# A change to a kernel

A Trainium2 kernel in raw Bass. Each change is traced through the code before it is run; then its result is given, and at the end why.

## The inputs

From the reference program:

~~~python
D_MODEL = 1024
BATCH = 1
SEQ = 512
DEPTH = 2
GRID_W = 64
CTX_LEN = 256
N_AB = (DEPTH + 1) // 2
N_C = DEPTH // 2
A_HEADS = 8
A_KV_HEADS = 2
A_HEAD_DIM = 64
A_WIDTH = A_HEADS * A_HEAD_DIM
A_KV_WIDTH = A_KV_HEADS * A_HEAD_DIM
WINDOW = 128
Q_BLOCK = WINDOW
ROPE_BASE = 10000.0
B_WIDTH = D_MODEL // 2
CONV_W = 3
AB_IN_WIDTH = 2 * A_WIDTH + 2 * A_KV_WIDTH + 4 * B_WIDTH
AB_OUT_WIDTH = A_WIDTH + B_WIDTH
C_HEADS = 8
C_KEY_DIM = 128
C_VAL_DIM = D_MODEL // C_HEADS
C_F_WIDTH = C_HEADS * C_KEY_DIM
C_I_WIDTH = C_HEADS * C_VAL_DIM
C_IN_WIDTH = 3 * C_F_WIDTH + 2 * C_I_WIDTH
CHUNK = 32
DEEPNORM_ALPHA = (2 * DEPTH) ** 0.25
DEEPNORM_BETA = (8 * DEPTH) ** -0.25
LN_EPS = 1e-5
RMS_EPS = 1e-6
N_EVEN = (DEPTH + 1) // 2
N_ODD = DEPTH // 2
HEAD_DIM = 64
ATT_HEADS = D_MODEL // (2 * HEAD_DIM)
ATT_WIDTH = ATT_HEADS * HEAD_DIM
ROPE_DIM = HEAD_DIM // 4
ROPE_THETA = 500000.0
DILATED_BRANCHES = ((128, 1), (512, 4), (2048, 16))
ATT_BLOCK = 128
NEG_INF = -1e30
def setup_inputs(seed=0):
    out = dict(first_inputs(seed))
    for name, value in second_inputs(seed + 1).items():
        if name != "x":
            out[name + "_2"] = value
    return out
def setup_inputs(seed=0):
    import zlib
    import numpy as np
    out = dict(_drawn_inputs(seed))
    spreads = {}
    factors = {'ctx': 3.771,
     'sink_ab': 64.0,
     'gnorm_c': 6.724,
     's5_a_re_2': 200.0,
     'rg_conv_b_2': 3.287,
     'rg_b_r_2': 62.602,
     'rg_b_i_2': 26.327,
     's5_a_im_2': 30.32,
     's5_log_dt_2': 36.08,
     's5_b_re_2': 42.248,
     's5_b_im_2': 40.176,
     's5_c_re_2': 41.632,
     's5_c_im_2': 40.872}
    for name, (base, spread) in spreads.items():
        noise = np.random.default_rng([zlib.crc32(name.encode()), seed]).standard_normal(out[name].shape)
        drawn = base * np.exp(spread * noise) if base else spread * noise
        out[name] = __import__('jax').numpy.asarray(drawn.astype(out[name].dtype))
    for name, factor in factors.items():
        out[name] = (out[name] * factor).astype(out[name].dtype)
    return out
~~~

## The kernel

This version passes the check below. Parts that the changes do not touch are left out, as marked.

~~~python
from contextlib import ExitStack
import numpy as np
import concourse.bass as bass
from concourse import mybir
F32 = mybir.dt.float32
U32 = mybir.dt.uint32
I32 = mybir.dt.int32
ALU = mybir.AluOpType
ACT = mybir.ActivationFunctionType
AX = mybir.AxisListType
P = 128
D = 1024
KD = D // P
L = 512
LC = 256
TL = L // P
TC = LC // P
LT = L + LC
HEADS = 8
# ... lines 20 to 27 left out
WC = 256
WSLOTS = 3
HH = 2
# ... lines 31 to 99 left out
def program(nc, a, out, stop=99):
    lay, tw = table_layout()
    ctx = ExitStack()
    with ctx:
        sems = {}
        def sem(name):
            if name not in sems:
                sems[name] = ctx.enter_context(nc.semaphore(name))
            return sems[name]
# ... lines 109 to 115 left out
        def view(at, *dims, name="part"):
            made_views[0] += 1
            t = nc.alloc_sbuf_tensor_at(f"{name}{made_views[0]}", [P, *dims], F32, offset=base + 4 * at)
            return t[(slice(None),) * (1 + len(dims))]
# ... lines 120 to 124 left out
        VEC = view(take_words(256), 256, name="vectors")
        MOD = view(take_words(96), 2, 24, 2, name="mods")
        SC = view(take_words(16), KD, 2, name="silu_cond")
        SM = view(take_words(512), 512, name="small")
# ... lines 129 to 135 left out
        HT = view(ht_at, KD, LT, name="acts")
# ... lines 137 to 170 left out
        HZ, HT_, HK, HP = hg
# ... lines 172 to 185 left out
        STEPS = [(hb, d) for hb in range(HEADS // HH) for d in range(2)]
        products = {}
        def c_slots(st):
            hb, d = STEPS[st]
            units = [("z", st + 1, part) for part in range(3)] if st + 1 < len(STEPS) else []
# ... lines 191 to 292 left out
            return sem("products_filled"), products[unit] + 1
        def product_emptied(unit):
            return sem("products_emptied"), products[unit] + 1
# ... lines 296 to 302 left out
        V_C, V_CC, V_BADA, V_CONV, V_NPRE, V_NFFN = 0, 8, 16, 64, 76, 92
# ... lines 304 to 358 left out
        NT_ATT = {"A": TL + TC, "E": TL}
# ... lines 360 to 366 left out
        def _(pe):
# ... lines 368 to 419 left out
            def split_f(name, pieces, eng, ctx_on, xh, xl, by="a", ready=None):
                hi, lo = split_chunk(name, pieces, by=by)
                for part, t0, n in ((".lat", 0, L), (".ctx", L, LC))[:2 if ctx_on else 1]:
                    ps = take(name + part, eng)
                    for m in range(2):
                        ms, o = slice(m * P, (m + 1) * P), ps[:, m * n:(m + 1) * n]
# ... lines 426 to 433 left out
            def split_t(name, wt, c0, tiles, eng, yh, yl, w_hi=W_HI, ready=None):
                hi, lo = split_chunk(name, cols(wt, c0), KD, w_hi)
                for gi, g in enumerate([g for g in (range(0, 4), range(4, 6)) if g.start < tiles]):
                    ps = take(f"{name}.t{gi}", eng)
                    for j, t in enumerate(g):
                        o, ts = ps[:, j * WC:(j + 1) * WC], slice(t * P, (t + 1) * P)
# ... lines 440 to 582 left out
            def y_product(o, t, hi, lo):
                ts = slice(t * P, (t + 1) * P)
# ... lines 585 to 600 left out
            def between(unit):
# ... lines 602 to 615 left out
                ms = slice(m * P, (m + 1) * P)
# ... lines 617 to 658 left out
                    pe.wait_ge(sem("products_emptied"), n - 1)
# ... lines 660 to 675 left out
                last.then_inc(sem("products_filled"), 1)
                if part == C_PARTS[kind] - 1:
                    released.append((sem("products_filled"), n + 1))
            def levels(st, i):
                d = STEPS[st][1]
                pe.wait_ge(sem("hg_w"), 7 * st + i + 1)
# ... lines 682 to 701 left out
            for st, (hb, d) in enumerate(STEPS):
                b, q = st % 2, hb % 2
                K_, Q_, I_ = HK[b], HQ[q], HI[q]
# ... lines 705 to 709 left out
                pe.wait_ge(sem("hg_k"), st + 1)
                pe.wait_ge(*product_emptied(("q", hb, 1)))
# ... lines 712 to 718 left out
                for part, chs in enumerate((seq[0:4], seq[4:5])):
                    ps = take(f"kt{st}.{part}", "a")
                    for j, ch in enumerate(chs):
                        for h in range(HH):
                            o = (HH * j + h) * P
                            last = pe.transpose(ps[:, o:o + P], HZ[b][:, h, ch * P:(ch + 1) * P], IDENT)
# ... lines 725 to 729 left out
                pe.wait_ge(*product_emptied(("i", hb, 2)))
# ... lines 731 to 746 left out
                for j in range(2, 6):
                    for h in range(HH):
                        o = seq[j] * WC + h * P
                        last = pe.matmul(ps[:, o:o + P], HT_[b][:, h, seq[j] * P:(seq[j] + 1) * P], HS[:, j - 1, h, :],
# ... lines 751 to 886 left out
            def ffn(l, n):
# ... lines 888 to 892 left out
                for what, half, c in ffn_steps():
# ... lines 894 to 904 left out
                    for ci, kt in enumerate(DOWN[half]):
# ... lines 906 to 908 left out
                        for t in range(TL):
                            o = pair[t // 2][:, t % 2 * 512:(t % 2 + 1) * 512]
                            ts = slice(t * P, (t + 1) * P)
# ... lines 912 to 945 left out
            for c in range(4):
                hi, lo = split_chunk(f"om{c}", cols(a["od_w_out_2"][0], c * WC))
                ps = take(f"om{c}.t0", "a")
                for k in range(KD):
                    if c == 0:
                        pe.wait_ge(sem("rg_out_lo"), k + 1)
                    for t in range(TL):
                        o, ts = ps[:, t * WC:(t + 1) * WC], slice(t * P, (t + 1) * P)
# ... lines 954 to 982 left out
        def _(act):
            ch_ = Chain(act, "act_chain")
            link = ch_.link
            def pair(label, dst, c, ctx_, func=ACT.Copy):
                n, t0 = (LC, L) if ctx_ else (L, 0)
                act.wait_ge(*fill_of(label))
                act.activation(dst[:, 2 * c:2 * c + 2, t0:t0 + n], bank(label)[:, 0:2 * n].rearrange("p (m t) -> p m t", m=2),
                               func).then_inc(emptied["a"], 1)
            def hi_upto(name):
                while made["a"] <= split_no[name]:
# ... lines 993 to 1000 left out
                    act.activation(w_hi[:, 0:kt, :], WR[:, slot, 0:kt, :], ACT.Copy).then_inc(done, 1)
            def bcast_row(dst, src):
                return act.dma_start(dst, src.partition_broadcast(P))
# ... lines 1004 to 1011 left out
            for t in range(6):
                act.wait_ge(*fill_of(f"h0.{t}"))
                act.activation(HT[:, :, t * P:(t + 1) * P], bank(f"h0.{t}")[:, :].rearrange("p (k c) -> p k c", k=KD),
                               ACT.Copy).then_inc(emptied["a"], 1)
            def mod_row_copy(l, j):
# ... lines 1017 to 1019 left out
                act.activation(MR[0:2, j % 2, :], bank(f"mr{l}.{j}")[0:2, 0:WC], ACT.Copy).then_inc(emptied["a"], 1)
            def mod_columns(l, j):
                act.wait_ge(*fill_of(f"mod{l}.{j}"))
                for m in range(2):
                    g = 24 * l + 2 * j + m
                    ins = act.activation(MOD[:, l, 2 * j + m, :], bank(f"mod{l}.{j}")[:, 2 * m:2 * m + 2], ACT.Identity,
                                         bias=VEC[:, V_BADA + g:V_BADA + g + 1])
# ... lines 1027 to 1033 left out
            def gate_tables():
                for j in range(2):
                    act.wait_ge(*fill_of(f"gate0.{j}"))
                    ps = bank(f"gate0.{j}")
                    act.activation(GT[:, j, :], ps[:, :], ACT.Copy).then_inc(emptied["a"], 1)
# ... lines 1039 to 1042 left out
            for i in range(2 * KD):
                t0, t1 = ((0, L), (L, LT))[i // KD]
                act.wait_ge(sem("h0_made"), i + 1)
                act.activation(H_HI[:, i % KD, t0:t1], HT[:, i % KD, t0:t1], ACT.Copy).then_inc(sem("h_hi"), 1)
# ... lines 1047 to 1067 left out
            act.activation(AVT[:, :, :], ring[units["vtok"][0] % 3][:, 0:6 * P].rearrange("p (t c) -> p t c", t=6), ACT.Copy).then_inc(emptied["a"], 1)
# ... lines 1069 to 1071 left out
            def attention(kind, PB, PT, scale, sink, between, fill=None):
                n = NT_ATT[kind] * HEADS
                for what, i in att_events(n, FILLS[kind]):
# ... lines 1075 to 1077 left out
                    elif what == "scores":
# ... lines 1079 to 1088 left out
                        ins = act.activation(PB[:, i % 2, 0:nb * P], ps[:, 0:nb * P], ACT.Exp,
                                             bias=SM[:, col:col + 1], scale=scale,
                                             accum_out=SM[:, col + 8:col + 9])
                        ins.then_inc(emptied["a"], 1)
                        if h == HEADS - 1 and sink:
                            act.wait_ge(sem(f"{kind}_sinkarg"), qt + 1)
                            s0 = 64 + 8 * (qt % 2)
                            act.activation(SM[:, s0:s0 + 8], SM[:, s0:s0 + 8], ACT.Exp).then_inc(sem(f"{kind}_sink"), 1)
                    elif what == "turn" and i % 2 == 0:
# ... lines 1098 to 1102 left out
                        act.activation(PT[:, i % 2, 0:nb * P], ps[:, 0:nb * P], ACT.Copy).then_inc(emptied["a"], 1)
            def y_hi(qt):
                ts = slice(qt * P, (qt + 1) * P)
                act.wait_ge(sem("conv"), 8)
                act.wait_ge(*read_of(f"Ao{qt}"))
                act.activation(Y_HI[:, :, ts], AY[:, :, ts], ACT.Copy).then_inc(sem("y_hi"), 1)
            names = [f"{nm}{c}" for nm, _ in AB_BETWEEN for c in range(2)]
            def woven(unit):
                if unit[0] == "mod":
                    if unit[1]:
                        mod_columns(1, unit[1] - 1)
                    mod_row_copy(1, unit[1])
                    if unit[1] == MOD_FIRST - 1:
                        hi_upto("y0.0")
                elif unit[0] == "y":
                    if unit[1:] == (0, 0):
                        mod_columns(1, MOD_FIRST - 1)
                    if unit[2] == 0:
                        hi_upto(f"y0.{unit[1] + 1}" if unit[1] < 3 else "yc0.0")
                elif unit[2:] == (0, 0) and unit[:2] != ("cg", 1):
                    hi_upto(names[names.index(f"{unit[0]}{unit[1]}") + 1])
            attention("A", APB, APT, 0.125, True, lambda i: y_hi(i - 36) if 36 <= i < 40 else None, woven)
            for qt in range(4, 6):
                y_hi(qt)
            for unit in Y_AFTER:
                woven(unit)
            hi_upto("yc0.3")
            def ln_root(k, t0, t1):
                act.wait_ge(sem("ln_var"), k)
                act.activation(SM[:, 96 + t0:96 + t1], SM[:, 96 + t0:96 + t1], ACT.Sqrt).then_inc(sem("ln_root"), 1)
            ln_root(1, 0, 4)
            ln_root(2, 4, 6)
            mod_run(1, MOD_FIRST, 12)
            for t in (1, 3, 5):
                act.wait_ge(*fill_of(f"h1.{t}"))
                j = 0 if t < TL else 1
                for k in range(KD):
                    ins = act.activation(HT[:, k, t * P:(t + 1) * P], bank(f"h1.{t}")[:, k * P:(k + 1) * P], ACT.Identity,
                                         bias=MOD[:, 1, k, j:j + 1], scale=MOD[:, 1, 8 + k, j:j + 1])
                ins.then_inc(emptied["a"], 1)
            if stop <= 1:
                return
            bcast_row(GN, a["gnorm_c"][0]).then_inc(sem("gn_in"), 16)
            act.wait_ge(*fill_of("gate1.0"))
            ps = bank("gate1.0")
            act.activation(GT[:, 0, :], ps[:, :], ACT.Copy).then_inc(emptied["a"], 1)
            def take_product(unit):
                kind, k, part = unit
                act.wait_ge(*product_filled(unit))
                ps = product_bank(unit)
                two = ps[:, :].rearrange("p (t c) -> p t c", t=2)
                if kind == "z" and part < 2:
                    ins = act.activation(HZ[k % 2][:, part, 0:L], ps[:, 0:L], ACT.Copy)
                elif kind == "z":
                    ins = act.activation(HZ[k % 2][:, :, L:LT], two, ACT.Copy)
                elif kind == "q":
                    ins = act.activation(HQ[k % 2][:, part, :], ps[:, 0:L], ACT.Silu)
                elif kind == "i":
                    ins = act.activation(HI[k % 2][:, 2 * part:2 * part + 2, :], two, ACT.Copy)
                else:
                    ins = act.activation(CG[:, 2 * part:2 * part + 2, k * WC:(k + 1) * WC], two, ACT.Silu)
                ins.then_inc(sem("products_emptied"), 1)
            DEC = [SM[:, 128 + 12 * b:140 + 12 * b] for b in range(2)]
            def log1p_exp(st):
                t = HT_[st % 2]
# ... lines 1168 to 1192 stand in the diff
            level_exp(0)
            level_exp(1)
            for st, (hb, d) in enumerate(STEPS):
                more = st + 1 < len(STEPS)
                slots = c_slots(st)
                def between(i):
                    if slots[i]:
                        take_product(slots[i])
                if st:
                    act.wait_ge(*fill_of(f"su{st - 1}.1"))
                for part, n in enumerate((4 * HH, HH)):
                    act.wait_ge(*fill_of(f"kt{st}.{part}"))
                    act.activation(HKT[part][:, :, :], bank(f"kt{st}.{part}")[:, 0:n * P].rearrange("p (h c) -> p h c", h=n),
                                   ACT.Copy).then_inc(emptied["a"], 1)
                level_exp(7 * st + 2)
                between(0)
                level_exp(7 * st + 3)
                between(1)
# ... lines 1211 to 1221 stand in the diff
                    state_factors(st + 1)
                between(5)
                if more:
                    level_exp(7 * st + 7)
                    level_exp(7 * st + 8)
                between(6)
                between(7)
            act.wait_ge(sem("c_ms"), 1)
            act.activation(SM[:, 160:192], SM[:, 160:192], ACT.Sqrt).then_inc(sem("c_root"), 1)
            act.dma_start(SM[32:48, 240:242], a["s5_log_dt_2"][0].rearrange("(j g) -> j g", g=2)).then_inc(sem("s5_dt_in"), 16)
            act.dma_start(SROW[0:16, :], a["s5_a_re_2"][0].rearrange("(j g) p -> j (g p)", g=2)).then_inc(sem("s5_rows_in"), 16)
            act.dma_start(SROW[16:32, :], a["s5_a_im_2"][0].rearrange("(j g) p -> j (g p)", g=2)).then_inc(sem("s5_rows_in"), 16)
            for s in range(CH):
                act.dma_start(SROW[48:64, 32 * s:32 * s + 32], a["s5_d_2"][0].rearrange("(j g) c -> j (g c)", g=2)).then_inc(sem("s5_rows_in"), 16)
            for k, nm in enumerate(("re", "im")):
                act.dma_start(SCRAW[k], a[f"s5_c_{nm}_2"][0].rearrange("(i g) c p -> (g c) i p", i=4)).then_inc(sem("s5_c_in"), 16)
                act.dma_start(SBRAW[k], a[f"s5_b_{nm}_2"][0].rearrange("(j g) p c -> (g p) j c", g=2)).then_inc(sem("s5_b_in"), 16)
            bcast_row(BC[:, 0, :], a["ln_g"][1]).then_inc(sem("bc_in"), 16)
            bcast_row(BC[:, 1, :], a["ln_b"][1]).then_inc(sem("bc_in"), 16)
            hi_upto("y1.1")
            for t in range(4):
                act.wait_ge(*fill_of(f"cy{t}"))
                ps = bank(f"cy{t}")
                ts = slice(t * P, (t + 1) * P)
                act.activation(HT[:, :, ts], ps[:, :].rearrange("p (k c) -> p k c", k=KD), ACT.Copy).then_inc(emptied["a"], 1)
                act.wait_ge(*read_of(f"cy{t}"))
                act.activation(C_HI[:, :, ts], HT[:, :, ts], ACT.Copy).then_inc(sem("cy_hi"), 1)
            pr = lambda k: SPR[:, k, :]
            act.wait_ge(*read_of("s5rows"))
            act.activation(pr(2), pr(2), ACT.Exp).then_inc(sem("s5_dt"), 1)
            act.wait_ge(sem("s5_ang"), 1)
            act.activation(pr(5), pr(3), ACT.Exp)
            act.activation(pr(2), pr(3), ACT.Exp, scale=float(CH))
            act.activation(pr(6), pr(6), ACT.Sin)
            act.activation(pr(7), pr(7), ACT.Sin).then_inc(sem("s5_sc"), 1)
            hi_upto("y1.3")
            ln_root(3, 0, 4)
            if stop <= 2:
                return
            def row_stats(name, at, ready=None, lo=0, hi=D, col=200):
                src, junk = at
                for t in range(TL):
                    if ready:
                        act.wait_ge(sem(ready), t + 1)
                    ins = act.activation(junk[:, t, lo:hi], src[:, t, lo:hi], ACT.Square, accum_out=SM[:, col + t:col + t + 1])
                ins.then_inc(sem(name), 1)
            def root(name, n):
                act.wait_ge(sem(name + "_ms"), n)
                act.activation(SM[:, 200:204], SM[:, 200:204], ACT.Sqrt).then_inc(sem(name + "_root"), 1)
            def pre_norm(n, ready, dst):
                row_stats("rms_sum", (X, dst), ready)
                root("rms", 2 * n - 1)
                act.wait_ge(sem("rms_inv"), 2 * n - 1)
                for t in range(TL):
                    act.activation(dst[:, t, :], X[:, t, :], ACT.Copy, scale=SM[:, 200 + t:201 + t]).then_inc(sem("xn_ready"), 1)
            def post_norm(n, name, dst, junk, ahead):
                for c in range(4):
                    act.wait_ge(*fill_of(f"{name}{c}.t0"))
                    ps = bank(f"{name}{c}.t0")
                    ins = act.activation(dst[:, :, c * WC:(c + 1) * WC], ps[:, :].rearrange("p (t c) -> p t c", t=4), ACT.Copy)
# ... lines 1282 to 1284 left out
                    if c >= 2:
                        act.wait_ge(*read_of(f"{name}{c}.t0"))
                        row_stats("rms_part" if c == 2 else "rms_sum", (dst, junk), None, 3 * WC * (c - 2), WC * (c + 1), 204 if c == 2 else 200)
# ... lines 1288 to 1291 left out
            def s5_weights(k):
                act.wait_ge(*fill_of(f"sw{k}1"))
                act.activation(SWT[k][:, 8:16, :], bank(f"sw{k}1")[:, :].rearrange("p (j c) -> p j c", j=8),
                               ACT.Copy).then_inc(emptied["a"], 1)
# ... lines 1296 to 1300 left out
            for c in range(2):
                act.wait_ge(*fill_of(f"eu{c}"))
                act.activation(U_TOK[:, 8 * c:8 * c + 8, :, :].rearrange("p j s c -> p s j c"),
                               bank(f"eu{c}")[:, :].rearrange("p (s j c) -> p s j c", s=CH, j=8), ACT.Copy).then_inc(emptied["a"], 1)
            for k in range(2):
                s5_weights(k)
            for k in range(2):
                act.activation(SBR4[k][:, :, :, :], SBB[k].unsqueeze(2).to_broadcast([P, PAIRS, CH, SC_]),
                               ACT.Copy).then_inc(sem("s5_rep"), 1)
# ... lines 1310 to 1316 left out
            for c in range(2):
                act.wait_ge(*fill_of(f"ev{c}.t0"))
                ps = bank(f"ev{c}.t0")
                act.activation(EV[:, :, c * WC:(c + 1) * WC], ps[:, :].rearrange("p (t c) -> p t c", t=4), ACT.Copy).then_inc(emptied["a"], 1)
# ... lines 1321 to 1323 left out
            def glu(unit):
                c = unit[1]
                act.wait_ge(*fill_of(f"glu{c}"))
                act.activation(EU[:, 2 * c:2 * c + 2, :], bank(f"glu{c}")[:, :].rearrange("p (m t) -> p m t", m=2),
                               ACT.Sigmoid).then_inc(emptied["a"], 1)
# ... lines 1329 to 1332 left out
            for t in range(TL):
                ts = slice(t * P, (t + 1) * P)
                act.wait_ge(*read_of(f"Eo{t}"))
                act.activation(E_HI[:, :, ts], EY[:, :, ts], ACT.Copy).then_inc(sem("ey_hi"), 1)
# ... lines 1337 to 1339 left out
            def x_hi_parts(index):
                for t in range(TL):
                    ts = slice(t * P, (t + 1) * P)
                    act.wait_ge(*read_of(f"n{index + 2}.{t}"))
                    act.activation(X_HI[:, :, ts], NT[:, :, ts], ACT.Copy).then_inc(sem("x_hi"), 1)
            def ffn(l, n, ready):
                pre_norm(n, ready, FX)
                x_hi_parts(2 * l)
                for step, (what, half, c) in enumerate(ffn_steps()):
                    if what == "pair":
# ... lines 1350 to 1356 left out
                        act.activation(F_HI[c - HALVES[half][0]][:, :, :], FSG[:, q % 2], ACT.Copy).then_inc(sem("f_hi"), 1)
                    else:
                        if half == 0:
                            for g in range(2):
                                act.wait_ge(*fill_of(f"fm{l}0{c}.{g}"))
                                act.activation(FX[:, 2 * g:2 * g + 2, c * 512:(c + 1) * 512],
                                               bank(f"fm{l}0{c}.{g}")[:, :].rearrange("p (t c) -> p t c", t=2), ACT.Copy).then_inc(emptied["a"], 1)
# ... lines 1364 to 1376 left out
            link(act.activation(SM[:, 216:224], SM[:, 216:224], ACT.Exp, scale=-1.0))
            act.activation(SM[:, 216:224], SM[:, 216:224], ACT.Ln, bias=ONES[:, 0:1]).then_inc(sem("lam_ln"), 1)
            pair("rz0.lat", RZG, 0, 0, ACT.Gelu_apprx_tanh)
            for nm, dst, v0 in (("r", RA, V_BR), ("i", RGI, V_BI)):
                for h in range(4):
                    act.wait_ge(*fill_of(f"rg{nm}{h}"))
                    ps = bank(f"rg{nm}{h}")
                    for m in range(2):
                        t = 2 * h + m
                        last = act.activation(dst[:, t, :], ps[:, m * L:(m + 1) * L], ACT.Sigmoid, bias=VEC[:, v0 + t:v0 + t + 1])
# ... lines 1387 to 1392 left out
            for t in range(8):
                link(act.activation(RTH[:, t, :], RA[:, t, :], ACT.Tanh, scale=SM[:, 224 + t:225 + t]))
                act.activation(RA[:, t, :], RA[:, t, :], ACT.Exp, scale=SM[:, 232 + t:233 + t]).then_inc(sem("rg_a"), 1)
# ... lines 1396 to 1404 left out
            for t in range(8):
                act.wait_ge(sem("rg_out"), t + 1)
                act.activation(R_HI[:, t, :], RM[:, t, :], ACT.Copy).then_inc(sem("rg_out_hi"), 1)
# ... lines 1408 to 1412 left out
        def _(dve):
            ch_ = Chain(dve, "dve_chain")
            link = ch_.link
            def gate_diag(l, n):
                for j in range(n):
                    if j:
                        dve.wait_ge(*fill_of(f"gate{l}.{j - 1}"))
                    dve.tensor_tensor(DG[:, :, :], IDENT.unsqueeze(1).to_broadcast([P, KD, P]),
                                      MOD[:, l, 16:24, j].unsqueeze(2).to_broadcast([P, KD, P]),
# ... lines 1422 to 1431 left out
            def join_part(label, c, t0, nt, tmp):
                dve.wait_ge(*fill_of(label))
                gate = GT[:, 0 if t0 < TL else 1, c * WC:(c + 1) * WC].unsqueeze(1).to_broadcast([P, nt, WC])
# ... lines 1435 to 1439 left out
            def join_gated(name, tiles, tmp, between):
                for c in range(4):
                    for g, t0, nt in ((0, 0, 4), (1, 4, 2)):
# ... lines 1443 to 1446 left out
                        gate = GT[:, g, c * WC:(c + 1) * WC].unsqueeze(1).to_broadcast([P, nt, WC])
# ... lines 1448 to 1453 left out
            def layer_norm(k, name, t0, t1, bc_count, between=None):
# ... lines 1455 to 1465 left out
                for t in range(t0, t1):
                    link(dve.scalar_tensor_tensor(out=X[:, t, :], in0=X[:, t, :], scalar=SM[:, 104 + 2 * t:105 + 2 * t],
                                                  in1=BC[:, 0, :], op0=ALU.subtract, op1=ALU.mult))
# ... lines 1469 to 1499 left out
            cosb = lambda n: tab("cos_ax").unsqueeze(1).to_broadcast([P, n, L])
            sinb = lambda n: tab("sin_ax").unsqueeze(1).to_broadcast([P, n, L])
# ... lines 1502 to 1563 left out
            def attention(kind, PT, OT, scale, sink, finish, between, fill=None):
                n = NT_ATT[kind] * HEADS
                for what, i in att_events(n, FILLS[kind]):
# ... lines 1567 to 1569 left out
                    elif what == "scores":
# ... lines 1571 to 1584 left out
                        ins = dve.tensor_scalar(SM[:, col:col + 1], SM[:, 80:81], -scale,
# ... lines 1586 to 1599 left out
                    elif what == "finish":
# ... lines 1601 to 1614 left out
                        dve.tensor_tensor(OT[:, qt % 2, :].rearrange("p (h c) -> p h c", h=HEADS),
                                          obank[qt % 2][:, :].rearrange("p (h c) -> p h c", h=HEADS),
                                          SM[:, 82:90].unsqueeze(2).to_broadcast([P, HEADS, DH]),
# ... lines 1618 to 1637 left out
            DEC = [SM[:, 128 + 12 * b:140 + 12 * b].rearrange("p (h c) -> p h c", h=HH) for b in range(2)]
            PL = [SM[:, 352 + 12 * b:364 + 12 * b].rearrange("p (h c) -> p h c", h=HH) for b in range(2)]
            def abs_z(st):
                z = HZ[st % 2]
                dve.wait_ge(*product_emptied(("z", st, 2)))
                dve.scalar_tensor_tensor(out=HT_[st % 2][:, :, :], in0=z[:, :, :], scalar=-1.0, in1=z[:, :, :],
                                         op0=ALU.mult, op1=ALU.max).then_inc(sem("hg_abs"), 1)
            def log_f_and_sums(st):
                b = st % 2
                dve.wait_ge(sem("hg_ln"), st + 1)
                dve.scalar_tensor_tensor(out=HT_[b][:, :, :], in0=HZ[b][:, :, :], scalar=0.0, in1=HT_[b][:, :, :],
                                         op0=ALU.min, op1=ALU.subtract).then_inc(sem("hg_lf"), 1)
                dve.wait_ge(sem("hg_lf"), st + 1)
                for h in range(HH):
                    dve.tensor_tensor_scan(HP[b][:, h, 0:L], tab("chunk"), HT_[b][:, h, 0:L], 0.0, ALU.mult, ALU.add)
                    last = dve.tensor_tensor_scan(HP[b][:, h, L:LT], tab("chunk", 0, LC), HT_[b][:, h, L:LT], 0.0, ALU.mult, ALU.add)
                link(last)
                link(dve.tensor_copy(PL[b], HP[b][:, :, :].rearrange("p h (c t) -> p h c t", t=P)[:, :, :, P - 1]))
                dve.tensor_copy(DEC[b], PL[b]).then_inc(sem("hg_sums"), 1)
            def state_operands(st):
                b, q = st % 2, STEPS[st][0] % 2
                dve.wait_ge(sem("hg_k"), st + 1)
                dve.wait_ge(sem("hg_exps"), st + 1)
                dve.tensor_tensor(HZ[b][:, :, :], HZ[b][:, :, :], HK[b][:, :, :], ALU.mult).then_inc(sem("hg_ks"), 1)
                dve.wait_ge(*product_emptied(("q", STEPS[st][0], 1)))
                dve.tensor_tensor(HT_[b][:, :, 0:L], HT_[b][:, :, 0:L], HQ[q][:, :, :], ALU.mult).then_inc(sem("hg_qi"), 1)
            def level_operand(g):
                st, li = divmod(g, 7)
                hb, d = STEPS[st]
                dve.wait_ge(sem("hg_wexp"), g + 1)
                w4 = HW[g % 2][:, :, :].rearrange("p g (b s h) -> p g b s h", s=2, h=LEVELS[li])
                for side in range(2):
                    f = (HK[st % 2] if side == d else HQ[hb % 2])[:, :, 0:L]
                    f4 = f.rearrange("p g (b s h) -> p g b s h", s=2, h=LEVELS[li])
                    last = dve.tensor_tensor(w4[:, :, :, side, :], w4[:, :, :, side, :], f4[:, :, :, side, :], ALU.mult)
                last.then_inc(sem("hg_w"), 1)
            def diagonal(st):
                hb, d = STEPS[st]
                dve.wait_ge(*fill_of(f"dg{st}"))
                src = bank(f"dg{st}")[:, :].rearrange("p (j c) -> p j c", j=TL * HH)
                idb = IDENT.unsqueeze(1).to_broadcast([P, TL * HH, P])
# ... lines 1679 to 1686 left out
            def level_scores(st, i):
                hb, d = STEPS[st]
# ... lines 1689 to 1692 left out
                m = m.rearrange("p (b h) -> p b h", h=h2).unsqueeze(1).to_broadcast([P, TL * HH, nb, h2])
# ... lines 1694 to 1697 left out
            def states(st):
                b, seq = st % 2, hg_seq(STEPS[st][1])
                for part, js in enumerate((range(0, 4), range(4, 5))):
# ... lines 1701 to 1703 left out
                    for j in js:
# ... lines 1705 to 1708 left out
                        for h in range(HH):
                            ins = dve.scalar_tensor_tensor(out=HS[:, j, h, :], in0=HS[:, j - 1, h, :], scalar=DEC[b][:, h, seq[j]:seq[j] + 1],
# ... lines 1711 to 1716 left out
            def across(st):
                hb, d = STEPS[st]
# ... lines 1719 to 1738 left out
            for st, (hb, d) in enumerate(STEPS):
                more = st + 1 < len(STEPS)
# ... lines 1741 to 1752 left out
                if more:
# ... lines 1754 to 1756 left out
                if more:
# ... lines 1758 to 1762 left out
                if more:
# ... lines 1764 to 1770 left out
            dve.wait_ge(*product_emptied(("g", 3, 1)))
            g3 = lambda t: CG[:, t, :].rearrange("p (h c) -> p h c", h=HEADS)
            for t in range(TL):
                last = dve.tensor_tensor(g3(t), g3(t), GN.unsqueeze(1).to_broadcast([P, HEADS, P]), ALU.mult)
# ... lines 1775 to 1777 left out
            for t in range(TL):
                link(dve.tensor_tensor(o3(t), o3(t), MS[:, t, :].unsqueeze(2).to_broadcast([P, HEADS, P]), ALU.mult))
# ... lines 1780 to 1783 left out
            def sine_args(ang, s_, c_, tmp, ready):
# ... lines 1785 to 1791 left out
                link(dve.tensor_tensor(c_, c_, tmp, ALU.subtract))
# ... lines 1793 to 1798 left out
            sub = lambda o, x, y: link(dve.tensor_tensor(o, x, y, ALU.subtract))
# ... lines 1800 to 1833 left out
            def s5_inputs():
                dve.wait_ge(sem("s5_b_in"), 32)
                wr, wi = (pr(k).unsqueeze(2).to_broadcast([P, 16, 16]) for k in (11, 12))
# ... lines 1837 to 1847 left out
            dve.tensor_copy(SROW[32:48, :].rearrange("j (g p) -> j g p", g=2),
                            SM[32:48, 240:242].unsqueeze(2).to_broadcast([16, 2, DH])).then_inc(sem("s5_dt_rows"), 1)
# ... lines 1850 to 1869 left out
            def pre_norm(n, v0):
                inv_rms(2 * n - 1)
                for t in range(TL):
                    dve.wait_ge(*fill_of(f"n{n}.{t}"))
                    ps = bank(f"n{n}.{t}")
                    dve.tensor_tensor(HT[:, :, t * P:(t + 1) * P], ps[:, :].rearrange("p (k c) -> p k c", k=KD),
                                           VEC[:, v0:v0 + 8].unsqueeze(2).to_broadcast([P, KD, P]), ALU.mult).then_inc(emptied["v"], 1)
            def weighted(src, G, b, c):
                cs = slice(c * WC, (c + 1) * WC)
                link(dve.tensor_tensor(G[:, :, cs], src[:, :, cs], BC[:, b, cs].unsqueeze(1).to_broadcast([P, TL, WC]), ALU.mult))
# ... lines 1880 to 1898 left out
            def s5_readout():
                dve.wait_ge(sem("s5_h"), 1)
                ar, ai = (pr(k).unsqueeze(2).to_broadcast([P, PAIRS, SC_]) for k in (9, 10))
                for j in range(CH):
# ... lines 1903 to 1908 left out
                    ins = dve.tensor_tensor(im1, im1, ST4, ALU.subtract)
# ... lines 1910 to 1913 left out
            def s5_skips():
                for s in range(CH):
                    q = slice(32 * s, 32 * s + 32)
                    last = dve.tensor_tensor(SDG[q], IDENT[q, q].unsqueeze(1).to_broadcast([32, PAIRS, SC_]),
                                             SD[q].unsqueeze(2).to_broadcast([32, PAIRS, SC_]), ALU.mult)
# ... lines 1919 to 1921 left out
            def s5_turned(label, dst):
                dve.wait_ge(*fill_of(label))
                dve.tensor_copy(dst, bank(label)[:, :].rearrange("p (j c) -> p j c", j=8)).then_inc(emptied["v"], 1)
            def s5_kernel(u):
                dve.wait_ge(*fill_of(f"sk{u}"))
                ps = bank(f"sk{u}")
                for s in range(CH):
                    q = slice(32 * s, 32 * s + 32)
                    dst = HT[q, 4 * u:4 * u + 4, L:LT].rearrange("p k (h n) -> p k h n", h=2)
                    src = ps[q, :].rearrange("p (k h n) -> p k h n", k=4, h=2)
                    if s < CH - 1:
                        dve.tensor_copy(dst[:, :, :, 32 * s + 32:P], src[:, :, :, 32:P - 32 * s])
                    last = dve.tensor_tensor(dst[:, :, :, 32 * s:32 * s + 32], src[:, :, :, 0:32],
                                             SDG[q, 8 * u:8 * u + 8, :].rearrange("p (k h) c -> p k h c", h=2), ALU.add)
                last.then_inc(emptied["v"], 1)
            def s5_step(st):
# ... lines 1938 to 1953 left out
                link(dve.tensor_tensor(bi, bi, SP2, ALU.subtract))
                for j in range(4):
                    rho = pr(2)[:, 4 * st + j:4 * st + j + 1].to_broadcast([P, n])
# ... lines 1957 to 1970 left out
                dve.tensor_tensor(hr, hr, SP1[:, :, 0:n], ALU.subtract)
                dve.tensor_tensor(hi, hi, SP2[:, :, 0:n], ALU.add).then_inc(sem("s5_h"), 1)
            def s5_powers():
                ar, ai = (pr(k).unsqueeze(2).to_broadcast([P, PAIRS, SC_]) for k in (9, 10))
# ... lines 1975 to 1977 left out
                for s in range(CH - 2, -1, -1):
# ... lines 1979 to 1983 left out
                    dve.tensor_tensor(re1, re1, SDG, ALU.subtract)
# ... lines 1985 to 2002 left out
            cosb = lambda n: COSP.unsqueeze(1).to_broadcast([P, n, L])
            sinb = lambda n: SINP.unsqueeze(1).to_broadcast([P, n, L])
# ... lines 2005 to 2042 left out
            def split_norm(n, v0):
                inv_rms(2 * n - 1)
                for t in range(TL):
                    ts = slice(t * P, (t + 1) * P)
                    dve.wait_ge(*fill_of(f"n{n}.{t}"))
                    dve.tensor_tensor(NT[:, :, ts], bank(f"n{n}.{t}")[:, :].rearrange("p (k c) -> p k c", k=KD),
                                      VEC[:, v0:v0 + 8].unsqueeze(2).to_broadcast([P, KD, P]), ALU.mult).then_inc(emptied["v"], 1)
# ... lines 2050 to 2082 left out
                        dve.tensor_tensor(o, o, bank(f"fm{l}1{c}.{g}")[:, :].rearrange("p (t c) -> p t c", t=2), ALU.add).then_inc(emptied["v"], 1)
                    hi_upto(names[at + 1])
                    dve.wait_ge(*read_of(f"fm{l}1{c}.1"))
                    for x in range(2):
                        weighted(FX, FG, 1, 2 * c + x)
                post_norm(n, FG)
            ffn(0, 2, 96)
            if stop <= 4:
                return
            lam, sp = VEC[:, V_LAM:V_LAM + 8], SM[:, 216:224]
            dve.scalar_tensor_tensor(out=sp, in0=lam, scalar=-1.0, in1=lam, op0=ALU.mult, op1=ALU.max).then_inc(sem("lam_abs"), 1)
            hi_upto("rx0")
            split_norm(3, V_NPRE + 8)
            hi_upto("rx1")
            dve.wait_ge(sem("lam_ln"), 1)
            link(dve.tensor_scalar(SM[:, 224:232], lam, -1.0, 0.0, ALU.mult, ALU.max))
            link(dve.tensor_tensor(sp, sp, SM[:, 224:232], ALU.add))
            link(dve.tensor_scalar(SM[:, 224:232], sp, 8.0, None, ALU.mult))
            dve.tensor_scalar(SM[:, 232:240], sp, -8.0, None, ALU.mult).then_inc(sem("rg_sp"), 1)
            dve.wait_ge(sem("x_hi"), 2 * TL)
            dve.wait_ge(sem("x_lo"), 2 * TL)
            link(dve.memset(RXB[:, :, 0:3], 0.0))
            for t in range(8):
                c = t // 2
                if t % 2 == 0:
                    dve.wait_ge(*fill_of(f"rx{c}.lat"))
                    dve.tensor_copy(RXB[:, 2 * c:2 * c + 2, 3:3 + L], two(bank(f"rx{c}.lat"), L)).then_inc(emptied["v"], 1)
                    dve.wait_ge(*read_of(f"rx{c}.lat"))
                    if c < 3:
                        hi_upto(("rx2", "rx3", "rz0")[c])
                wcol = lambda j: VEC[:, V_RCW + 8 * j + t:V_RCW + 8 * j + t + 1]
                link(dve.tensor_scalar(RXC[:, t, :], RXB[:, t, 0:L], wcol(0), VEC[:, V_RCB + t:V_RCB + t + 1], ALU.mult, ALU.add))
                for j in (1, 2, 3):
                    ins = dve.scalar_tensor_tensor(out=RXC[:, t, :], in0=RXB[:, t, j:j + L], scalar=wcol(j), in1=RXC[:, t, :],
                                                   op0=ALU.mult, op1=ALU.add)
                    if j < 3:
                        link(ins)
                ins.then_inc(sem("rg_conv"), 1)
            dve.wait_ge(*read_of("rgi3"))
            dve.wait_ge(sem("rg_conv"), 8)
            for t in range(8):
                dve.wait_ge(sem("rg_a"), t + 1)
                dve.tensor_tensor(RGI[:, t, :], RGI[:, t, :], RXC[:, t, :], ALU.mult)
                if t >= 2:
                    dve.wait_ge(sem("rg_msq"), t - 1)
                link(dve.tensor_tensor(RA2[t % 2], RA[:, t, :], RA[:, t, :], ALU.mult))
                dve.scalar_tensor_tensor(out=RM[:, t, :], in0=RA2[t % 2], scalar=1.0, in1=RTH[:, t, :],
                                         op0=ALU.add, op1=ALU.mult).then_inc(sem("rg_msq"), 1)
            for t in range(8):
                dve.wait_ge(sem("rg_mult"), t + 1)
                link(dve.tensor_tensor(RGI[:, t, :], RGI[:, t, :], RM[:, t, :], ALU.mult))
                link(dve.tensor_tensor_scan(RXC[:, t, :], RA[:, t, :], RGI[:, t, :], 0.0, ALU.mult, ALU.add))
            dve.wait_ge(*read_of("rz3.lat"))
            for t in range(8):
                dve.tensor_tensor(RM[:, t, :], RXC[:, t, :], RZG[:, t, :], ALU.mult).then_inc(sem("rg_out"), 1)
            mixer_norm(3, "om", 128, MX3, G3)
            if stop <= 5:
                return
# ... lines 2141 to 2164 stand in the diff
                if g >= 2:
                    pool.wait_ge(*fill_of(f"lv{(g - 2) // 7}.{(g - 2) % 7}"))
                n = L // (2 * h2)
                p4 = HP[st % 2][:, :, 0:L].rearrange("p g (b s h) -> p g b s h", s=2, h=h2)
                w4 = HW[g % 2][:, :, :].rearrange("p g (b s h) -> p g b s h", s=2, h=h2)
                ref = p4[:, :, :, 0, h2 - 1:h2] if d == 0 else p4[:, :, :, 1, 0:1]
                ref = ref.to_broadcast([P, HH, n, h2])
                pool.tensor_tensor(w4[:, :, :, 0, :], ref, p4[:, :, :, 0, :], ALU.subtract)
                pool.tensor_tensor(w4[:, :, :, 1, :], p4[:, :, :, 1, :], ref, ALU.subtract).then_inc(sem("hg_warg"), 1)
            def lo_upto(name):
                while made["lo"] <= split_no[name]:
                    i = made["lo"]
                    slot, kt, w_hi = splits[i][:3]
                    pool.wait_ge(*splits[i][6:8])
                    pool.tensor_tensor(W_LO[slot][:, 0:kt, :], WR[:, slot, 0:kt, :], w_hi[:, 0:kt, :], ALU.subtract).then_inc(sem("w_lo"), 1)
                    made["lo"] += 1
            lo_upto("q0")
            for i in range(2 * KD):
                t0, t1 = ((0, L), (L, LT))[i // KD]
                pool.wait_ge(sem("h_hi"), i + 1)
                pool.tensor_tensor(H_LO[:, i % KD, t0:t1], HT[:, i % KD, t0:t1], H_HI[:, i % KD, t0:t1], ALU.subtract).then_inc(sem("h_lo"), 1)
            lo_upto("cg1")
            for qt in range(6):
                ts = slice(qt * P, (qt + 1) * P)
                if qt == 0:
                    lo_upto("y0.0")
                if qt == 4:
                    lo_upto("y0.3")
                pool.wait_ge(sem("y_hi"), qt + 1)
# ... lines 2194 to 2213 stand in the diff
            pool_link = Chain(pool, "pool_chain").link
            tt = pool.tensor_tensor
            EC, ES = lambda k: SPR[:, 14 + k, :], lambda k: SPR[:, 23 + k, :]
            def s5_powers():
                link = pool_link
                pool.wait_ge(sem("s5_sc"), 1)
                pool.tensor_copy(EC(0), SPR[:, 7, :])
                link(pool.tensor_copy(ES(0), SPR[:, 6, :]))
                t1, t2 = SP3[:, 0, 0:16], SP3[:, 0, 16:32]
                for k in range(8):
                    tt(t1, EC(k), EC(k), ALU.mult)
                    tt(ES(k + 1), EC(k), ES(k), ALU.mult)
                    link(tt(t2, ES(k), ES(k), ALU.mult))
                    tt(EC(k + 1), t1, t2, ALU.subtract)
                    link(tt(ES(k + 1), ES(k + 1), ES(k + 1), ALU.add))
            def s5_tables():
                link = pool_link
                def doubled(js, k):
                    n = 1 << k
                    lo, hi = slice(0, n), slice(n, 2 * n)
                    R, I = SCOS[:, js, :], SSIN[:, js, :]
                    m = js.stop - js.start
                    c, s_ = (v(2 + k)[:, js].unsqueeze(2).to_broadcast([P, m, n]) for v in (EC, ES))
                    T = tab("chunk", 0, m * n).rearrange("p (j t) -> p j t", j=m)
                    tt(R[:, :, hi], R[:, :, lo], c, ALU.mult)
                    tt(T, R[:, :, lo], s_, ALU.mult)
                    link(tt(I[:, :, hi], I[:, :, lo], s_, ALU.mult))
                    link(tt(R[:, :, hi], R[:, :, hi], I[:, :, hi], ALU.subtract))
                    link(tt(I[:, :, hi], I[:, :, lo], c, ALU.mult))
                    return tt(I[:, :, hi], I[:, :, hi], T, ALU.add)
                pool.memset(SCOS[:, :, 0:1], 1.0)
                link(pool.memset(SSIN[:, :, 0:1], 0.0))
                for k in range(6):
                    link(doubled(slice(0, PAIRS), k))
                pool.wait_ge(sem("x2_ready"), TL)
                link(doubled(slice(0, 8), 6))
                doubled(slice(8, PAIRS), 6).then_inc(sem("s5_tables"), 1)
                pool.wait_ge(sem("s5_tables"), 1)
            def x_lo_parts(index):
                for t in range(TL):
                    ts = slice(t * P, (t + 1) * P)
                    pool.wait_ge(sem("x_hi"), TL * index + t + 1)
                    pool.tensor_tensor(X_LO[:, :, ts], NT[:, :, ts], X_HI[:, :, ts], ALU.subtract).then_inc(sem("x_lo"), 1)
            def ffn(l):
                lo_upto(f"fg{l}.0")
                x_lo_parts(2 * l)
                lo_upto(f"fu{l}.0")
                names = []
                for what, half, c in ffn_steps():
                    names += [f"fg{l}.{c}", f"fu{l}.{c}"] if what == "pair" else [f"fm{l}{half}{c}.{ci}" for ci in range(3)]
                names += names[-1:] * 2
                at = 0
                for what, half, c in ffn_steps():
                    at += 2 if what == "pair" else 3
                    lo_upto(names[at])
                    if what == "pair":
                        q = l * (KF // 2) + c
                        pool.wait_ge(sem("f_hi"), q + 1)
                        i = c - HALVES[half][0]
                        pool.tensor_tensor(F_LO[i][:, :, :], FSG[:, q % 2], F_HI[i][:, :, :], ALU.subtract).then_inc(sem("f_lo"), 1)
                    lo_upto(names[at + 1])
            def own_lo(name, dst, src, hi, n, cut):
                for i in range(n):
                    pool.wait_ge(sem(f"{name}_hi"), i + 1)
                    pool.tensor_tensor(cut(dst, i), cut(src, i), cut(hi, i), ALU.subtract).then_inc(sem(f"{name}_lo"), 1)
# ... lines 2279 to 2321 left out
~~~

## The check

Each version is built for the chip and then run in the instruction-level simulator with its race detector on. The run must end, and the outputs must be finite and agree with the reference within bounds. A version can fail by a data race, a semaphore race, a deadlock, NaN or inf, wrong values, a read of memory that it has not written, or a refusal by the build. The simulator fills memory that was never written with NaN and refuses most reads of bytes that still belong to an earlier tile.

## Change 1, to the kernel above

~~~diff
--- before.py
+++ after.py
@@ -1168,25 +1168,37 @@
                 act.wait_ge(sem("hg_abs"), st + 1)
                 link(act.activation(t[:, :, :], t[:, :, :], ACT.Exp, scale=-1.0))
                 act.activation(t[:, :, :], t[:, :, :], ACT.Ln, bias=ONES[:, 0:1]).then_inc(sem("hg_ln"), 1)
+            PL = [SM[:, 352 + 12 * b:364 + 12 * b].rearrange("p (h c) -> p h c", h=HH) for b in range(2)]
             def keys(st):
-                act.wait_ge(sem("hg_karg"), st + 1)
-                k = HK[st % 2]
-                act.activation(k[:, :, :], k[:, :, :], ACT.Exp).then_inc(sem("hg_k"), 1)
+                if st >= 2:
+                    act.wait_ge(sem("hg_w"), 7 * (st - 1))
+                act.activation(HK[st % 2][:, :, :], HZ[st % 2][:, :, :], ACT.Sigmoid, scale=-1.0).then_inc(sem("hg_k"), 1)
             def state_factors(st):
                 b, d = st % 2, STEPS[st][1]
-                act.wait_ge(sem("hg_arg"), st + 1)
+                act.wait_ge(sem("hg_sums"), st + 1)
                 act.activation(DEC[b], DEC[b], ACT.Exp)
-                act.activation(HZ[b][:, :, :], (HP if d else HZ)[b][:, :, :], ACT.Exp)
-                act.activation(HT_[b][:, :, 0:L], (HT_ if d else HP)[b][:, :, 0:L], ACT.Exp).then_inc(sem("hg_exps"), 1)
+                if d:
+                    act.wait_ge(sem("hg_excl"), STEPS[st][0] + 1)
+                    act.activation(HZ[b][:, :, :], HP[b][:, :, :], ACT.Exp)
+                act.wait_ge(sem("hg_k"), st + 1)
+                for h in range(HH):
+                    for c in range(TL if d else TL + TC):
+                        cs = slice(c * P, (c + 1) * P)
+                        act.activation((HT_ if d else HZ)[b][:, h, cs], HP[b][:, h, cs], ACT.Exp, scale=-1.0, bias=PL[b][:, h, c:c + 1])
+                if d == 0:
+                    last = act.activation(HT_[b][:, :, 0:L], HP[b][:, :, 0:L], ACT.Exp)
+                else:
+                    last = act.activation(DEC[b][:, 0:1], DEC[b][:, 0:1], ACT.Copy)
+                last.then_inc(sem("hg_exps"), 1)
             def level_exp(g):
                 act.wait_ge(sem("hg_warg"), g + 1)
                 act.activation(HW[g % 2][:, :, :], HW[g % 2][:, :, :], ACT.Exp).then_inc(sem("hg_wexp"), 1)
             for part in range(3):
                 take_product(("z", 0, part))
+            keys(0)
             log1p_exp(0)
             for part in range(2):
                 take_product(("q", 0, part))
-            keys(0)
             for part in range(3):
                 take_product(("i", 0, part))
             state_factors(0)
@@ -1211,11 +1223,10 @@
                 level_exp(7 * st + 4)
                 between(2)
                 if more:
+                    keys(st + 1)
                     log1p_exp(st + 1)
                 level_exp(7 * st + 5)
                 between(3)
-                if more:
-                    keys(st + 1)
                 level_exp(7 * st + 6)
                 between(4)
                 if more:
@@ -2141,24 +2152,12 @@
             ffn(1, 4, 128)
         @block.gpsimd
         def _(pool):
-            PL = [SM[:, 352 + 12 * b:364 + 12 * b].rearrange("p (h c) -> p h c", h=HH) for b in range(2)]
-            def key_args(st):
-                b = st % 2
-                pool.wait_ge(sem("hg_lf"), st + 1)
-                pool.tensor_tensor(HK[b][:, :, :], HT_[b][:, :, :], HZ[b][:, :, :], ALU.subtract).then_inc(sem("hg_karg"), 1)
-            def state_args(st):
+            def exclusive(st):
                 b, d = st % 2, STEPS[st][1]
-                pool.wait_ge(sem("hg_sums"), st + 1)
                 if d == 1:
+                    pool.wait_ge(sem("hg_sums"), st + 1)
                     pool.tensor_tensor(HP[b][:, :, :], HP[b][:, :, :], HT_[b][:, :, :], ALU.subtract).then_inc(sem("hg_excl"), 1)
                     pool.wait_ge(sem("hg_excl"), STEPS[st][0] + 1)
-                pool.wait_ge(sem("hg_karg"), st + 1)
-                n = 4 if d else 6
-                dst = (HT_ if d else HZ)[b]
-                for h in range(HH):
-                    c3 = lambda ap: ap[:, h, 0:n * P].rearrange("p (c t) -> p c t", t=P)
-                    last = pool.tensor_tensor(c3(dst), PL[b][:, h, 0:n].unsqueeze(2).to_broadcast([P, n, P]), c3(HP[b]), ALU.subtract)
-                last.then_inc(sem("hg_arg"), 1)
             def level_args(g):
                 st, li = divmod(g, 7)
                 d, h2 = STEPS[st][1], LEVELS[li]
@@ -2194,20 +2193,16 @@
                 pool.tensor_tensor(Y_LO[:, :, ts], AY[:, :, ts], Y_HI[:, :, ts], ALU.subtract).then_inc(sem("y_lo"), 1)
             lo_upto("yc0.3")
             if stop >= 2:
-                key_args(0)
-                state_args(0)
+                pool.wait_ge(sem("hg_sums"), 1)
                 level_args(0)
                 level_args(1)
                 for st in range(len(STEPS)):
                     more = st + 1 < len(STEPS)
-                    for i in (2, 3, 4):
+                    for i in range(2, 7):
                         level_args(7 * st + i)
                     if more:
-                        key_args(st + 1)
-                    level_args(7 * st + 5)
-                    if more:
-                        state_args(st + 1)
-                    level_args(7 * st + 6)
+                        exclusive(st + 1)
+                        pool.wait_ge(sem("hg_sums"), st + 2)
                     if more:
                         level_args(7 * st + 7)
                         level_args(7 * st + 8)
~~~

### Trace

1. Inventory, in diff order.
 a. ACT gains a `PL` view, SM words 352 to 375, the same bytes as the DVE's `PL`.
 b. `keys(st)` becomes one Sigmoid from `HZ[st % 2]` into `HK[st % 2]` with scale -1. The `hg_karg` wait goes; from st 2 on there is a wait on `hg_w`.
 c. `state_factors` waits on `hg_sums` (plus `hg_excl` for d=1), then `hg_k`. It takes `Exp(PL - HP)` per head and chunk with a bias operand, and for d=1 ends in a one-column Copy of `DEC`.
 d. `keys(0)` moves up, directly after the three z products. `keys(st + 1)` moves before `log1p_exp(st + 1)`.
 e. Pool loses `key_args` and `state_args`, hence `hg_karg` and `hg_arg`. `exclusive` remains for d=1.
 f. The Pool loop now runs levels 2 to 6, then `exclusive(st + 1)`, then a `hg_sums` wait, then two levels of the next step.

2. The algebra of b. The old key was exp(log sigmoid(z) - z), which is sigmoid(-z). `Sigmoid` with `scale=-1.0` over `HZ` gives the same value. Shapes are both [P, HH, LT]. The function and immediate scale are legal on ACT, and `ACT.Sigmoid` is already used elsewhere in the kernel.

3. The algebra of c. The old argument was PL[c] - HP, followed by Exp. Now func(scale*in + bias) with scale -1 and bias `PL[b][:, h, c:c + 1]` is the same. With d=0: 2 heads x 6 chunks cover 768 columns of `HZ`, and `HT_[..., 0:L]` takes Exp(HP). With d=1: `HZ` takes Exp(HP), and 2 x 4 chunks cover 512 columns of `HT_`. The bias is a [P,1] fp32 SBUF operand, which is legal. Values and coverage agree.

4. Who writes `PL` before ACT reads it? The DVE does `link(dve.tensor_copy(PL[b], ...))`, then `dve.tensor_copy(DEC[b], PL[b]).then_inc(sem("hg_sums"), 1)`. ACT waits on `hg_sums` st + 1. The next write of the same `PL[b]` is at step st + 2, behind `hg_ln` st + 3, which ACT raises after its reads. That is ordered.

5. Counts and deadlock. `hg_excl` rises only at st 1, 3, 5, 7, and `STEPS[st][0] + 1` is 1, 2, 3, 4. That matches. At start: z products, `keys(0)`, `hg_abs`, `hg_ln`, `hg_sums` 1, then `state_factors(0)` with `hg_k` 1 already issued. Pool passes `hg_sums` 1 and supplies levels 0 and 1. In a middle trip, st=3, Pool runs levels 23 to 27, while ACT does `keys(4)` and `log1p_exp(4)` before `level_exp(26)`; `keys(4)` needs `hg_w` 21, all of step 2. ACT's `state_factors(4)` comes after `level_exp(27)`, whose argument Pool has made by then. On the last trip, st=7, `more` is false. No cycle shows in the printed lines. The DVE loop's own waits are left out.

6. Is `HK[b]` free when `keys(2)` overwrites it? `hg_w` 7 follows the last level operand of step 0 on the DVE. ACT itself waited for `kt0.0`, whose PE transposes read `HZ` after `hg_ks`, hence after the DVE product with `HK[0]`. The exact place of the diagonal matmul on the PE is left out. Nothing printed contradicts this.

7. Who writes `HZ` before `keys` reads it? The call order is now:
 `for part in range(3): take_product(("z", 0, part))`
 `keys(0)`.
 `take_product` writes `HZ[0][:, 0, 0:L]`, `HZ[0][:, 1, 0:L]`, then `HZ[0][:, :, L:LT]`, each an ACT activation with `.then_inc(sem("products_emptied"), 1)`. `keys(0)` skips its only wait since `if st >= 2` is false, then reads all of `HZ[0]`. The reader is the very next ACT instruction after the last writer. Does any wait stand between? Part 0 and part 1 are followed only by waits for later fills; after part 2 there is no wait at all.

8. Does ACT's FIFO order close it? The Trainium skill's Vector engine page says the pipeline drain does not make a same-engine read-after-write safe. It reports the same stale read for a ScalarE accumulator used by the next op, and a stale tail of a tile that the previous op wrote. ACT's order of issue is therefore not completion. The kernel's own ACT code treats it so: `link(act.activation(t..., ACT.Exp, scale=-1.0))` stands before the Ln over the same tile, and `post_norm` waits on `read_of` before `row_stats` rereads ACT's own output. The removed path had cover: the old `keys` waited on `hg_karg`, which came through `hg_lf`, `hg_ln` and `hg_abs`, and `abs_z` waits on `product_emptied(("z", st, 2))`. Now `log1p_exp`'s `hg_abs` wait stands after `keys`. The question stays open, as an unordered write and read of `HZ[0]` on every schedule.

9. Later steps. At st=0, `keys(1)` follows `between(2)` with no wait inside `keys`; `c_slots` starts with the three z parts, so slot 2 plausibly wrote the last one, though its remaining lines are left out. From st=2, the `hg_w` wait concerns the step before last and says nothing of the new `HZ`. The same hazard recurs.

10. The opposite hazard: `state_factors` for d=1 writes `HZ` before its `hg_k` wait. `keys` precedes `log1p_exp` on ACT, so `hg_ln` follows the keys' completion, and `hg_sums` follows that through the DVE. The wait on `hg_sums` orders it. Pool's read of `HT_` in `exclusive` is closed by `hg_excl`.

11. The closing Copy for d=1 reads `DEC[b][:, 0:1]`, written by `act.activation(DEC[b], DEC[b], ACT.Exp)` earlier in the same call. No wait in between refers to that Exp: `hg_excl` is raised by Pool from `hg_sums`, and `hg_k` was raised before it. Nine activations lie between, so stale data is unlikely, but no semaphore orders the pair. This is a second unordered read-after-write, first met at st=1.

12. Weighing. Algebra, counts and buffer reuse hold in the printed lines. The first fault met is `keys(0)` reading `HZ[0]` straight after ACT's own unsynchronised writes, certain on every schedule; the `DEC` Copy comes later. The race detector should report ACT against ACT on `HZ`. The forecast is a data race.

Verdict before the run: it fails with a data race (chance of passing: 8 in 100).

### Result

The version failed with a data race.

~~~text
RaceCondition: Single-core race (core 0)
READ(h_z25_73) without proper synchronization with prior op WRITE(h_z25_73) which is Activation instruction #252, but this READ is only synchronized with Activation instructions through #250.
Prior Instruction I-12281 : ACT Activation wait:S[products_filled]>=3 out=[dt.float32@h_z25_73_set+512:[[1536, 128], [768, 2], [1, 256]]] in=[dt.float32@obank0_set:[[512, 128], [1, 512]], 0, 1, 0] func=ActivationFunctionType.Copy  update:S[products_emptied]++1
Current Instruction I-12282 : ACT Activation out=[dt.float32@h_k29_77_set:[[1536, 128], [1, 1536]]] in=[dt.float32@h_z25_73_set:[[1536, 128], [1, 1536]], 0, -1, 0] func=ActivationFunctionType.Sigmoid  update:S[hg_k]++1
~~~

## Trying a fix

Steps 7 and 8 found it: `h_z25_73` is `HZ[0]`, prior I-12281 (Activation #252) the third z copy, current I-12282 `keys(0)`'s Sigmoid, synchronized only through #250. `keys` needs `abs_z`'s product wait, covering step 9 too. Step 11's `DEC` pair is the same slip.

~~~diff
--- before.py
+++ after.py
@@ -1173,4 +1173,5 @@
                 if st >= 2:
                     act.wait_ge(sem("hg_w"), 7 * (st - 1))
+                act.wait_ge(*product_emptied(("z", st, 2)))
                 act.activation(HK[st % 2][:, :, :], HZ[st % 2][:, :, :], ACT.Sigmoid, scale=-1.0).then_inc(sem("hg_k"), 1)
             def state_factors(st):
@@ -1185,9 +1186,7 @@
                     for c in range(TL if d else TL + TC):
                         cs = slice(c * P, (c + 1) * P)
-                        act.activation((HT_ if d else HZ)[b][:, h, cs], HP[b][:, h, cs], ACT.Exp, scale=-1.0, bias=PL[b][:, h, c:c + 1])
+                        last = act.activation((HT_ if d else HZ)[b][:, h, cs], HP[b][:, h, cs], ACT.Exp, scale=-1.0, bias=PL[b][:, h, c:c + 1])
                 if d == 0:
                     last = act.activation(HT_[b][:, :, 0:L], HP[b][:, :, 0:L], ACT.Exp)
-                else:
-                    last = act.activation(DEC[b][:, 0:1], DEC[b][:, 0:1], ACT.Copy)
                 last.then_inc(sem("hg_exps"), 1)
             def level_exp(g):
~~~

The wait makes every Sigmoid follow the last z copy of its own step. It adds no cycle: `log1p_exp`, next on ACT, already depends on that count through `hg_abs`. For d=1 the last chunk Exp now raises `hg_exps`, so the unordered `DEC` reread is gone and the count stays. The remaining risk is a reuse of `HK`, `HP` or `HT_` resting on left-out DVE and PE lines; it looks moderate. Chance of passing: 80 in 100.

The patched version passed the check.

The pass supports the counts, and also the buffer reuse that the forecast doubted; it was not run on a chip. The wait cures the fault in `keys` for every `st`, and gives up no part of the change's aim. Dropping the `DEC` Copy and raising `hg_exps` from the last chunk Exp was not tested alone, so that hunk is not proven necessary.

## Why change 1 failed

The rule, from the race message: a read must be ordered after the write before it, on one engine too. A wait does this when its count is reached only after that write, either directly or through a chain of other engines. The old chain from `abs_z` to `hg_karg` supplied that before the change.

For the chip, the Trainium skill's Vector engine page measured stale DVE reads and, on ScalarE, a stale accumulator output used as `scale`; that `keys(0)` would read stale `HZ[0]` there is inferred, not run.

The trace in hindsight. The forecast of a data race was right, and steps 7 and 8 decided it. Step 6 leaned on left-out PE lines and step 9 on the left-out rest of `c_slots`; the stop at `keys(0)` leaves the recurrence in later steps not run. The patched version's pass supports step 5's finding of no deadlock, and steps 2 and 3 on the values. Step 11's count of nine activations holds (1 + 8). The patched version drops that Copy, so whether the checker would have reported it is not run.

When an instruction is moved or re-sourced so that it reads a tile its own engine has just written, check that a wait on the last writer's increment, or on a count reached only after that write, or an explicit drain of that engine, stands before it. When a wait on another engine's semaphore is dropped, trace which earlier writes it had covered through its chain.
